# A change to a kernel

A Trainium2 kernel in raw Bass. Each change is traced through the code before it is run; then its result is given, and at the end why.

## The inputs

From the reference program:

~~~python
D_MODEL = 1024
BATCH = 1
SEQ = 256
DEPTH = 2
N_MIXERS = 2
DIFF_HEAD_DIM = 64
DIFF_HEADS = D_MODEL // (2 * DIFF_HEAD_DIM)
MOBA_HEAD_DIM = 64
MOBA_HEADS = D_MODEL // MOBA_HEAD_DIM
MOBA_BLOCK = 256
MOBA_TOPK = 3
Q_BLOCK = 128
MOBA_Q_CHUNK = 16
D_FF = 2816
N_EXPERTS = 8
TOP_K_EXPERTS = 2
D_EXPERT = 3584
NORM_EPS = 1e-6
SUBLN_EPS = 1e-5
N_DIFF_LAYERS = (DEPTH + 1) // 2
N_MOBA_LAYERS = DEPTH // 2
kernel_name = 'hybrid_diffattn_moba_moe_trunk'
_drawn_inputs = setup_inputs
def setup_inputs(seed: int = 0) -> dict:
    key = jax.random.key(seed)
    ks = jax.random.split(key, 18)
    D = D_MODEL
    nrm = jax.random.normal
    return {
        'x': nrm(ks[0], (BATCH, SEQ, D), jnp.float32),
        'norm_mix': 1.0 + 0.02 * nrm(ks[1], (DEPTH, D), jnp.float32),
        'norm_ffn': 1.0 + 0.02 * nrm(ks[2], (DEPTH, D), jnp.float32),
        'diff_w_qkv': nrm(ks[3], (N_DIFF_LAYERS, D, 3 * D), jnp.float32) * D ** -0.5,
        'diff_w_o': nrm(ks[4], (N_DIFF_LAYERS, D, D), jnp.float32) * D ** -0.5,
        'diff_lambda': 0.1 * nrm(ks[5], (N_DIFF_LAYERS, 4, DIFF_HEAD_DIM), jnp.float32),
        'diff_subln': 1.0 + 0.02 * nrm(ks[6], (N_DIFF_LAYERS, 2 * DIFF_HEAD_DIM), jnp.float32),
        'moba_w_qkv': nrm(ks[7], (N_MOBA_LAYERS, D, 3 * D), jnp.float32) * D ** -0.5,
        'moba_w_o': nrm(ks[8], (N_MOBA_LAYERS, D, D), jnp.float32) * D ** -0.5,
        'ffn_w_gate': nrm(ks[9], (N_DIFF_LAYERS, D, D_FF), jnp.float32) * D ** -0.5,
        'ffn_w_up': nrm(ks[10], (N_DIFF_LAYERS, D, D_FF), jnp.float32) * D ** -0.5,
        'ffn_w_down': nrm(ks[11], (N_DIFF_LAYERS, D_FF, D), jnp.float32) * D_FF ** -0.5,
        'moe_router': nrm(ks[12], (N_MOBA_LAYERS, D, N_EXPERTS), jnp.float32) * D ** -0.5,
        'moe_w_gate': nrm(ks[13], (N_MOBA_LAYERS, N_EXPERTS, D, D_EXPERT), jnp.float32) * D ** -0.5,
        'moe_w_up': nrm(ks[14], (N_MOBA_LAYERS, N_EXPERTS, D, D_EXPERT), jnp.float32) * D ** -0.5,
        'moe_w_down': nrm(ks[15], (N_MOBA_LAYERS, N_EXPERTS, D_EXPERT, D), jnp.float32) * D_EXPERT ** -0.5,
        'final_norm': 1.0 + 0.02 * nrm(ks[16], (D,), jnp.float32),
    }
def setup_inputs(seed=0):
    import zlib
    import numpy as np
    out = dict(_drawn_inputs(seed))
    spreads = {}
    factors = {}
    for name, (base, spread) in spreads.items():
        noise = np.random.default_rng([zlib.crc32(name.encode()), seed]).standard_normal(out[name].shape)
        drawn = base * np.exp(spread * noise) if base else spread * noise
        out[name] = __import__('jax').numpy.asarray(drawn.astype(out[name].dtype))
    for name, factor in factors.items():
        out[name] = (out[name] * factor).astype(out[name].dtype)
    return out
~~~

## The kernel

This version passes the check below. Parts that the changes do not touch are left out, as marked.

~~~python
import math
from contextlib import ExitStack
import numpy as np
import concourse.bass as bass
from concourse import mybir
F32 = mybir.dt.float32
F32R = mybir.dt.float32r
I32 = mybir.dt.int32
U32 = mybir.dt.uint32
ALU = mybir.AluOpType
ACT = mybir.ActivationFunctionType
AX = mybir.AxisListType
P = 128
GROUP = 512
RING = 7
HL = 6
AHEAD = 5
GS = 8
SLOT = GS * GROUP
POOL_EVERY = 4
POOL_GS = GS // POOL_EVERY
BIG = 1e30
def trunk(nc, x, norm_mix, norm_ffn, diff_w_qkv, diff_w_o, diff_lambda, diff_subln, moba_w_qkv, moba_w_o,
          ffn_w_gate, ffn_w_up, ffn_w_down, moe_router, moe_w_gate, moe_w_up, moe_w_down, final_norm, out):
    _, T, D = x.shape
    TB = T // P
    KD = D // P
    FF = ffn_w_gate.shape[2]
    E, DE = moe_w_gate.shape[1], moe_w_gate.shape[3]
    W = 512
    NF = -(-FF // W)
    NE = DE // W
    FBW = W // P
    PAIRS = D // P
    UNITS = PAIRS * TB
    EPS, SUB_EPS, SUB = 1e-6, 1e-5, 1.0 - (0.8 - 0.6 * math.exp(0.0))
    LAM_INIT = 0.8 - 0.6 * math.exp(0.0)
    SCALE = 64 ** -0.5
# ... lines 39 to 41 left out
    slots = []
    def cols(w, k, c, n):
        return w[0].rearrange("(k p) n -> p k n", p=P)[:, :, c:c + n]
    def rows(w, r, n):
        return w[0][r:r + n, :].rearrange("(g p) n -> p g n", p=P)
    first_slot = {}
    for layer, (wqkv, wo) in enumerate(((diff_w_qkv, diff_w_o), (moba_w_qkv, moba_w_o))):
# ... lines 49 to 67 left out
    NS = len(slots)
    first_group = [sum(g for _, g in slots[:s]) for s in range(NS + 1)]
    NG = first_group[NS]
    STEPS = UNITS + 2
    FILL = ([5, 3, 4, 3, 3, 3, 3, 3, 3, 2, 0, 0, 0, 1, 1, 1, 0, 0], [5, 3, 4, 3, 3, 3, 3, 3, 3, 2, 0, 0, 0, 1, 1, 1, 1, 1])
    LATE = 2
    HALF_BUILD = 12
    filled = [[first_group[first_slot["qkv", layer] + 2] + sum(FILL[layer][:t]) for t in range(STEPS + 1)]
              for layer in range(2)]
    ends = [[[s for s in range(first_slot["qkv", layer] + 2, first_slot["wo", layer])
              if filled[layer][t] < first_group[s + 1] <= filled[layer][t + 1]] for t in range(STEPS)]
            for layer in range(2)]
    assert all(filled[layer][11] == first_group[first_slot["wo", layer]] for layer in range(2))
    group_of = [(s, g) for s in range(NS) for g in range(slots[s][1])]
    by_pool = [g % POOL_EVERY == POOL_EVERY - 1 for _, g in group_of]
    pool_upto = [sum(by_pool[:n]) for n in range(NG + 1)]
    dve_upto = [n - pool_upto[n] for n in range(NG + 1)]
    item_slots = [("gate", 0), ("up", 0)]
    for c in range(1, NE):
        item_slots += [("gate", c), ("up", c), ("down", c - 1)]
    item_slots += [("down", NE - 1)]
    item_slot = {key: j for j, key in enumerate(item_slots)}
    IS = len(item_slots)
    IG = GS * IS
    LAST_TURN = GS * item_slot["down", NE - 2] + 4
    assert IS % RING == 0 and IG % HL == 0 and all(g == GS for _, g in slots[-RING:])
    with ExitStack() as ctx:
        def sb(name, shape, dt=F32, stack=ctx):
            return stack.enter_context(nc.sbuf_tensor(name, shape, dt))
        def sem(name):
            return ctx.enter_context(nc.semaphore(name))
        ring = sb("ring", [P, RING, SLOT])
        whi = sb("whi", [P, HL, GROUP], F32R)
        wlo = sb("wlo", [P, HL, GROUP], F32R)
        xhi = sb("xhi", [P, KD, T], F32R)
        xlo = sb("xlo", [P, KD, T], F32R)
        res = sb("res", [P, TB, D])
# ... lines 105 to 109 left out
        before = sb("before", [P, P])
# ... lines 111 to 138 left out
        hhi = sb("hhi", [P, FBW, T], F32R)
        hlo = sb("hlo", [P, FBW, T], F32R)
        ihi = sb("ihi", [P, KD, P], F32R)
        ilo = sb("ilo", [P, KD, P], F32R)
# ... lines 143 to 178 left out
        psA = ctx.enter_context(nc.psum_tensor("psA", [P, 2, W], F32))
        psB = ctx.enter_context(nc.psum_tensor("psB", [P, 2, W], F32))
        psY = ctx.enter_context(nc.psum_tensor("psY", [P, 4, W], F32))
# ... lines 182 to 186 left out
        first_half = sem("first_half")
        slot_full = [sem(f"slot_full{r}") for r in range(RING)]
        hi_done = sem("hi_done")
        lo_dve = sem("lo_dve")
        lo_pool = sem("lo_pool")
        group_used = sem("group_used")
        consts = sem("consts")
        gains_T = sem("gains_T")
# ... lines 195 to 252 left out
        def repeat(ap, dim, n):
            layout = [list(d) for d in ap.ap]
            return bass.AP(ap.tensor, ap.offset, layout[:dim] + [[0, n]] + layout[dim:])
        def row_part(t, tb, half):
            return t[:, :, :].rearrange("p k t -> p (k t)")[:, tb * D + half * W:tb * D + (half + 1) * W]
        def place_of(c):
            return slice(c % 2 * P, c % 2 * P + P)
        def flat(t, w):
            return t[:, :, :].rearrange("p b n -> p (b n)")[:, 0:w * TB]
        def hid_parts(c):
            if c % 2 == 0:
                return hhi, hlo
            return [t[:, :, :].rearrange("p (b a) n -> p b (a n)", a=2) for t in (ihi, ilo)]
        def f(ap):
            return ap.bitcast(F32)
        def ring_group(s, g):
            return ring[:, s % RING, g * GROUP:(g + 1) * GROUP]
        def wait_group(eng, n):
            if by_pool[n]:
                eng.wait_ge(lo_pool, pool_upto[n + 1])
            else:
                eng.wait_ge(lo_dve, dve_upto[n + 1])
        def n_items(eng):
            eng.wait_ge(table_set, 1)
            return eng.value_load(extra[0:1, 0:1], min_val=0, max_val=3) + E
        def slot_landed(i, j):
            r = (NS + j) % RING
            dense = sum(1 for s in range(NS) if s % RING == r)
            return i * (16 * IS // RING) + 16 * (dense + j // RING + 1)
        def used_at(i, m):
            return i * IG + (NG + m)
        def wait_item_group(eng, i, m):
            pool_m, rest = divmod(m, POOL_EVERY)
            if rest == POOL_EVERY - 1:
                eng.wait_ge(lo_pool, i * (IG // POOL_EVERY) + (pool_upto[NG] + pool_m + 1))
            else:
                eng.wait_ge(lo_dve, i * (IG - IG // POOL_EVERY) + (dve_upto[NG] + m - pool_m + 1))
        BUILDS = [("norm", 0), ("attn", 0), ("norm", 1), ("norm", 2), ("attn", 1), ("norm", 3)]
        ROWS_BEFORE = [0, 2, 4, 6, None, 8]
        GAIN_ROW = (0, 2 * KD, KD, 3 * KD)
        PARTS = [(half, tb) for half in range(2) for tb in range(TB)]
        ROWS_GAINED = 11
        def turned(b, q):
            if BUILDS[b][0] == "norm":
                return psY[:, q, :]
            return psA[:, q, :] if q < 2 else psY[:, q - 2, :]
        @block.sync
        def _(sp):
            for tb in range(TB):
                sp.dma_start(res[:, tb, :], x[0, tb * P:(tb + 1) * P, :]).then_inc(x_in[tb], 16)
            sp.dma_start(gain_rows[0:2 * KD, :], norm_mix.rearrange("l (k p) -> (l k) p", p=P)).then_inc(gains_in, 16)
            sp.dma_start(gain_rows[2 * KD:4 * KD, :], norm_ffn.rearrange("l (k p) -> (l k) p", p=P)).then_inc(gains_in, 16)
            sp.dma_start(gain_rows[4 * KD:4 * KD + 1, :], diff_subln[:, :]).then_inc(gains_in, 16)
            for s, (src, groups) in enumerate(slots):
                if s == 2:
                    sp.dma_start(lam, diff_lambda[0].partition_broadcast(P)).then_inc(lam_in, 16)
                    sp.dma_start(rt[:, :, :], moe_router[0].rearrange("(k p) e -> p k e", p=P)).then_inc(router_in, 16)
                if s >= RING:
                    n = first_group[s - RING + 1]
                    sp.wait_ge(lo_dve, dve_upto[n])
                    sp.wait_ge(lo_pool, pool_upto[n])
                dst = ring[:, s % RING, 0:groups * GROUP].rearrange("p (k n) -> p k n", n=src.shape[2])
                if s == 0:
                    sp.dma_start(dst[:, 0:KD // 2, :], src[:, 0:KD // 2, :]).then_inc(first_half, 16)
                    dst, src = dst[:, KD // 2:, :], src[:, KD // 2:, :]
                sp.dma_start(dst, src).then_inc(slot_full[s % RING], 16)
            dve_past = sp.alloc_register("dve_past")
            pool_past = sp.alloc_register("pool_past")
            sp.reg_mov(dve_past, dve_upto[NG] + (GS - POOL_GS) * (1 - RING))
            sp.reg_mov(pool_past, pool_upto[NG] + POOL_GS * (1 - RING))
            def load(r, dst, src):
                sp.wait_ge(lo_dve, dve_past)
                sp.wait_ge(lo_pool, pool_past)
                sp.dma_start(dst, src).then_inc(slot_full[r], 16)
                sp.reg_add(dve_past, dve_past, GS - POOL_GS)
                sp.reg_add(pool_past, pool_past, POOL_GS)
            def item(e):
                for j, (kind, c) in enumerate(item_slots):
                    r = (NS + j) % RING
                    if kind == "down":
                        src = moe_w_down[0][e, c * W:(c + 1) * W, :].rearrange("(g p) n -> p g n", p=P)
                    else:
                        w = moe_w_gate if kind == "gate" else moe_w_up
                        src = w[0][e, :, c * W:(c + 1) * W].rearrange("(k p) n -> p k n", p=P)
                    load(r, ring[:, r, :].rearrange("p (k n) -> p k n", n=src.shape[2]), src)
            with sp.Fori(0, E) as i:
                item(i)
            n = n_items(sp)
            with sp.If(n > E):
                with sp.Fori(E, n) as i:
                    e = sp.value_load(extra[0:1, bass.ds(i - (E - 1), 1)], min_val=0, max_val=E - 1)
                    item(e)
            r = NS % RING
            load(r, ring[:, r, 0:2], moe_w_down[0][0, 0:P, 0:2])
            for tb in range(TB):
                sp.wait_ge(out_rows, tb + 1)
                sp.dma_start(out[0, tb * P:(tb + 1) * P, :], rowbuf[:, tb, :]).then_inc(stored, 16)
            sp.wait_ge(stored, 16 * TB)
        @block.scalar
        def _(act):
            split = [0]
            def split_to(n):
                for m in range(split[0], min(n, NG)):
                    s, g = group_of[m]
                    if m == 0:
                        act.wait_ge(first_half, 16)
                    elif g == (0 if s else GS // 2):
                        act.wait_ge(slot_full[s % RING], 16 * (s // RING + 1))
                    if m >= HL:
                        act.wait_ge(group_used, m - HL + 1)
                    nc.scalar.copy(whi[:, m % HL, :], ring_group(s, g)).then_inc(hi_done, 1)
                split[0] = max(split[0], min(n, NG))
            def square_sums(norm):
                for part, (half, tb) in enumerate(PARTS):
                    if norm == 0:
                        act.wait_ge(x_in[tb], 16)
                    elif norm < 4:
                        act.wait_ge(res_done, 4 * (norm - 1) + part + 1)
                    else:
                        act.wait_ge(add_done, n * TB + (part + 1))
                    cs = slice(half * W, (half + 1) * W)
                    nc.scalar.activation(rowbuf[:, tb, cs], res[:, tb, cs], ACT.Square, scale=D ** -0.5,
                                         accum_out=ssq[:, norm, half, tb:tb + 1]).then_inc(ssq_done, 1)
            def build(b, first=0, last=KD // 2):
                kind, j = BUILDS[b]
                for q in range(first, last):
# ... lines 379 to 402 left out
            def copy_probT(layer, u):
                n = UNITS * layer + u
                blocks = (u % TB + 1) * (1 if layer == 0 else 2)
                act.wait_ge(probT_done, n + 1)
                if u >= 2:
                    act.wait_ge(pv_done, n - 1)
                nc.scalar.copy(probsT[:, u % 2, 0:blocks, :], psY[:, 2, 0:blocks * P]).then_inc(probT_out, 1)
            def head_square(u):
                pair, tb = u // TB, u % TB
                at = tb * (PAIRS // 2) + pair % (PAIRS // 2)
                act.wait_ge(o_done, u + 1)
                if u >= 1:
                    act.wait_ge(o_ssq, u)
                nc.scalar.activation(junk[:, :], rowbuf[:, tb, pair * P:(pair + 1) * P], ACT.Square,
                                     accum_out=head_ssq[:, pair // (PAIRS // 2), at:at + 1]).then_inc(o_ssq, 1)
# ... lines 418 to 433 left out
            for layer in range(2):
# ... lines 435 to 467 left out
                if layer == 0:
                    build(2)
                    for c in range(NF):
                        w = width[c]
                        split_to(first_group[gate_slot[c] + 1] + AHEAD)
                        act.wait_ge(group_used, first_group[gate_slot[c] + 1])
                        if c:
                            act.wait_ge(hlo_done, c)
# ... lines 476 to 480 left out
                        if c >= 2:
                            act.wait_ge(group_used, first_group[down_slot[c - 2] + 1])
                        nc.scalar.copy(flat(hid_parts(c)[0], w), flat(hidT, w)).then_inc(hhi_done, 1)
                    split_to(first_group[first_slot["qkv", 1]] + AHEAD)
            act.wait_ge(router_in, 16)
            nc.scalar.copy(rt_hi[:, :, :], rt[:, :, :]).then_inc(rt_split, 1)
            nc.scalar.copy(ident_r[:, :], ident[:, :])
            nc.scalar.copy(count[:, 0, :], ones[:, :])
            nc.scalar.copy(count[:, 1, :], before[:, :]).then_inc(count_set, 1)
            build(5)
            for half in range(2):
# ... lines 492 to 496 left out
                for tb in range(TB):
                    nc.scalar.copy(row_part(xhi, tb, half), rowbuf[:, tb, half * W:(half + 1) * W]).then_inc(rowhi_done, 1)
            def item_split(i, first, last):
                for m in range(first, last):
                    j, g = m // GS, m % GS
                    r = (NS + j) % RING
                    if g == 0:
                        act.wait_ge(slot_full[r], slot_landed(i, j))
                    act.wait_ge(group_used, used_at(i, m - HL + 1))
                    nc.scalar.copy(whi[:, (NG + m) % HL, :], ring[:, r, g * GROUP:(g + 1) * GROUP]).then_inc(hi_done, 1)
            def gather_hi(i, q):
                act.wait_ge(gather_mm, 2 * i + (q + 1))
                nc.scalar.copy(ihi[:, 4 * q:4 * q + 4, :], psY[:, 2 + q, :]).then_inc(ihi_done, 1)
            def hidden_hi(i, c):
                act.wait_ge(m_hidT, i * NE + (c + 1))
                nc.scalar.copy(hhi[:, :, place_of(c)], psB[:, 1, :].rearrange("p (b t) -> p b t", t=P)).then_inc(m_hhi, 1)
            nc.scalar.activation(small[:, 8:9], ones[:, 0:1], ACT.Silu)
            item_split(0, 0, AHEAD)
            gather_hi(0, 0)
            n = n_items(act)
            with act.Fori(0, n) as i:
                done = AHEAD
                for c in range(NE):
# ... lines 520 to 526 left out
                    if c:
                        hidden_hi(i, c - 1)
                    act.wait_ge(group_used, used_at(i, stop - AHEAD))
                    nc.scalar.activation(hid, psA[:, 0, :], ACT.Silu).then_inc(m_silu, 1)
                stop = LAST_TURN + AHEAD
# ... lines 532 to 544 left out
        def _(pool):
            links = [0]
            def link(ins):
                links[0] += 1
                ins.then_inc(chain_pool, 1)
                pool.wait_ge(chain_pool, links[0])
            def select(ap, fill, op, base, pattern, per_row):
                return nc.gpsimd.affine_select(out=ap, in_=ap, compare_op=op, fill=fill, base=base,
                                               pattern=pattern, channel_multiplier=per_row)
# ... lines 554 to 566 left out
                                allow_small_or_imprecise_dtypes=True))
            link(select(dist[:, 0:P], BIG, ALU.is_ge, 0, [[-1, P]], 1))
            select(dist[:, P:3 * P], BIG, ALU.is_ge, P, [[-1, T]], 1).then_inc(consts, 1)
            halved = [0]
            def halve_to(n):
                for m in range(halved[0], min(n, NG)):
                    if by_pool[m]:
                        s, g = group_of[m]
                        pool.wait_ge(hi_done, m + 1)
                        nc.gpsimd.tensor_tensor(wlo[:, m % HL, :], ring_group(s, g), f(whi[:, m % HL, :]),
                                                ALU.subtract).then_inc(lo_pool, 1)
                halved[0] = max(halved[0], min(n, NG))
            def root(norm):
                for tb in range(TB):
                    at = rstd[:, norm, tb:tb + 1]
                    pool.wait_ge(ssq_done, 4 * norm + PARTS.index((0, tb)) + 1)
                    link(nc.gpsimd.tensor_scalar(at, ssq[:, norm, 0, tb:tb + 1], EPS, None, ALU.add))
                    pool.wait_ge(ssq_done, 4 * norm + PARTS.index((1, tb)) + 1)
                    link(nc.gpsimd.tensor_tensor(at, at, ssq[:, norm, 1, tb:tb + 1], ALU.add))
                    nc.gpsimd.tensor_tensor(at, at, halfneg[:, 0:1], ALU.pow).then_inc(rstd_done, 1)
            root(0)
            for half in range(2):
                if half == 0:
                    halve_to(filled[0][UNITS // 2 + 2] + AHEAD)
                else:
                    halve_to(first_group[first_slot["wo", 0] + 1])
                pool.wait_ge(o_ssq, (half + 1) * UNITS // 2)
                at = head_rstd[:, half, :]
                link(nc.gpsimd.tensor_scalar(at, head_ssq[:, half, :], 1.0 / P, SUB_EPS, ALU.mult, ALU.add))
                nc.gpsimd.tensor_tensor(at, at, halfneg[:, 0:PAIRS], ALU.pow).then_inc(o_rstd, 1)
            halve_to(first_group[first_slot["ffn", 0]] + HL)
            root(1)
            halve_to(first_group[first_slot["qkv", 1]] + HL)
            root(2)
            halve_to(NG)
            root(3)
            nc.gpsimd.memset(f(pickT[:, :]), 0.0)
            nc.gpsimd.memset(f(yhi[:, :]), 0.0)
            nc.gpsimd.memset(f(ylo[:, :]), 0.0).then_inc(ylo_done, 2)
            for part, (half, tb) in enumerate(PARTS):
                pool.wait_ge(rowhi_done, part + 1)
                nc.gpsimd.tensor_tensor(row_part(xlo, tb, half), rowbuf[:, tb, half * W:(half + 1) * W],
                                        f(row_part(xhi, tb, half)), ALU.subtract).then_inc(rowlo_done, 1)
            n = n_items(pool)
            with pool.Fori(0, n) as i:
                for m in range(POOL_EVERY - 1, IG, POOL_EVERY):
                    j, g = m // GS, m % GS
                    pool.wait_ge(hi_done, used_at(i, m + 1))
                    nc.gpsimd.tensor_tensor(wlo[:, (NG + m) % HL, :], ring[:, (NS + j) % RING, g * GROUP:(g + 1) * GROUP],
                                            f(whi[:, (NG + m) % HL, :]), ALU.subtract).then_inc(lo_pool, 1)
            root(4)
        @block.vector
        def _(dve):
            links = [0]
            def link(ins):
                links[0] += 1
                ins.then_inc(chain_dve, 1)
                dve.wait_ge(chain_dve, links[0])
            halved = [0]
            def halve_to(n):
                for m in range(halved[0], min(n, NG)):
                    if not by_pool[m]:
                        s, g = group_of[m]
                        dve.wait_ge(hi_done, m + 1)
                        nc.vector.tensor_tensor(wlo[:, m % HL, :], ring_group(s, g), f(whi[:, m % HL, :]),
                                                ALU.subtract).then_inc(lo_dve, 1)
                halved[0] = max(halved[0], min(n, NG))
            def norm_diag(norm):
                for tb in range(TB):
                    dve.wait_ge(rstd_done, TB * norm + tb + 1)
                    nc.vector.tensor_scalar(rowbuf[:, tb, 0:P], ident[:, :], rstd[:, norm, tb:tb + 1], None,
                                            ALU.mult).then_inc(rows_done, 1)
            def build(b, first=0, last=KD // 2):
                kind, j = BUILDS[b]
                for q in range(first, last):
# ... lines 642 to 670 left out
            def combine(u):
                keys = (u % TB + 1) * P
                dve.wait_ge(exp_done, u + 1)
                link(nc.vector.reciprocal(prob_inv[:, 0, u, :], prob_sum[:, 0, u, :]))
                link(nc.vector.tensor_scalar(mix[:, u:u + 1], prob_sum[:, 0, u, 0:1], prob_inv[:, 0, u, 1:2],
                                             small[:, 4:5], ALU.mult, ALU.mult))
                nc.vector.scalar_tensor_tensor(
                    out=probs[:, u % 2, 0, 0:keys], in0=probs[:, u % 2, 1, 0:keys], scalar=mix[:, u:u + 1],
                    in1=probs[:, u % 2, 0, 0:keys], op0=ALU.mult, op1=ALU.add).then_inc(mixed, 1)
            def invert(u):
                dve.wait_ge(exp_done, UNITS + u + 1)
                nc.vector.reciprocal(prob_inv[:, 1, u, :], prob_sum[:, 1, u, :]).then_inc(mixed, 1)
# ... lines 683 to 694 left out
            def norm_heads(half):
                dve.wait_ge(o_rstd, half + 1)
                for tb in range(TB):
                    rows_ = rowbuf[:, tb, half * W:(half + 1) * W].rearrange("p (h d) -> p h d", d=P)
                    factor = head_rstd[:, half, tb * (PAIRS // 2):(tb + 1) * (PAIRS // 2)]
                    ins = nc.vector.tensor_tensor(rows_, rows_, repeat(factor, 2, P), ALU.mult)
                ins.then_inc(rows_done, 1)
            def update_residual(end, bank):
                halve_to(end + AHEAD - 1)
                for half in range(2):
                    dve.wait_ge(group_used, end - 1 + half)
                    for tb in range(TB):
                        r = res[:, tb, half * W:(half + 1) * W]
                        nc.vector.tensor_tensor(r, bank(tb, half), r, ALU.add).then_inc(res_done, 1)
# ... lines 709 to 786 left out
            def expert_rows(half):
                ws = slice(half * W, (half + 1) * W)
                for tb in range(TB):
                    ins = nc.vector.scalar_tensor_tensor(
                        out=rowbuf[:, tb, ws], in0=res[:, tb, ws], scalar=rstd[:, 3, tb:tb + 1], in1=gain[:, ws],
                        op0=ALU.mult, op1=ALU.mult)
                ins.then_inc(rows_done, 1)
# ... lines 794 to 805 left out
            link(ins)
            nc.vector.tensor_tensor(wtmp[:, 1, :], top[:, :, 1], top[:, :, 0], ALU.subtract).then_inc(wdiff, 1)
            link(nc.vector.tensor_copy(top_atf[:, :, :], top_at[:, :, :]))
            link(nc.vector.tensor_tensor(chosen[:, :, :, :], repeat(repeat(expert_no[:, :], 1, TB), 1, 2),
# ... lines 810 to 817 left out
            def first_one_hots(i):
                for tb in range(TB):
                    ins = nc.vector.tensor_scalar(eqA[:, tb, :], slotno[:, :], key[:, 0, tb:tb + 1], None, ALU.is_equal)
                ins.then_inc(pick_set, 1)
# ... lines 822 to 829 left out
                nc.vector.tensor_scalar(key[:, :, :], key[:, :, :], -float(P), None, ALU.add).then_inc(pick_set, 1)
                dve.wait_ge(pick_set, 3 * i + 3)
            def item_halve(i, first, last):
                for m in range(first, last):
                    if m % POOL_EVERY != POOL_EVERY - 1:
                        dve.wait_ge(hi_done, used_at(i, m + 1))
                        g = m % GS
                        nc.vector.tensor_tensor(
                            wlo[:, (NG + m) % HL, :], ring[:, (NS + m // GS) % RING, g * GROUP:(g + 1) * GROUP],
                            f(whi[:, (NG + m) % HL, :]), ALU.subtract).then_inc(lo_dve, 1)
            def gather_lo(i, q):
                dve.wait_ge(ihi_done, 2 * i + (q + 1))
                nc.vector.tensor_tensor(
                    ilo[:, 4 * q:4 * q + 4, :].rearrange("p k t -> p (k t)"), psY[:, 2 + q, :],
                    f(ihi[:, 4 * q:4 * q + 4, :]).rearrange("p k t -> p (k t)"), ALU.subtract).then_inc(ilo_done, 1)
            def hidden_lo(i, c):
                dve.wait_ge(m_hhi, i * NE + (c + 1))
                nc.vector.tensor_tensor(hlo[:, :, place_of(c)], psB[:, 1, :].rearrange("p (b t) -> p b t", t=P),
                                        f(hhi[:, :, place_of(c)]), ALU.subtract).then_inc(m_hlo, 1)
            def add_scattered(i, tb):
                dve.wait_ge(scatter_mm, TB * i + (tb + 1))
                r = res[:, tb, :]
                nc.vector.tensor_tensor(r, psY[:, 2:4, :].rearrange("p b n -> p (b n)"), r, ALU.add).then_inc(add_done, 1)
            first_one_hots(0)
            one_hots(0)
# ... lines 855 to 930 left out
        def _(pe):
            mm = nc.tensor.matmul
            def three(ps, xh, xl, wh, wl, start, stop, shared=False):
                mm(ps, xh, wh, start=start, stop=False, skip_group_check=shared)
                mm(ps, xh, wl, start=False, stop=False, skip_group_check=shared)
                return mm(ps, xl, wh, start=False, stop=stop, skip_group_check=shared)
            def build(b, first=0, last=KD // 2):
                kind, j = BUILDS[b]
                for q in range(first, last):
                    if b == 4:
                        pe.wait_ge(o_done, UNITS + (q // 2 + 1) * UNITS // 2)
                    elif kind == "attn":
                        pe.wait_ge(rows_done, ROWS_BEFORE[b] + q // 2 + 1)
# ... lines 944 to 953 left out
                    ins.then_inc(turn_done, 1)
            def cols_group(s, g, b, ps):
                n = first_group[s] + g
                wait_group(pe, n)
                pe.wait_ge(xlo_done, 4 * b + g // 2 + 1)
                for tb in range(TB):
                    xs = slice(tb * P, (tb + 1) * P)
                    ins = three(ps[:, tb, :], xhi[:, g, xs], xlo[:, g, xs], whi[:, n % HL, :], wlo[:, n % HL, :],
                                g == 0, g == KD - 1)
                ins.then_inc(group_used, 1)
            def turned_group(s, g, b, ps, w=W):
                n, per = first_group[s] + g, GROUP // w
                wait_group(pe, n)
                for kk in range(per):
                    k = per * g + kk
                    pe.wait_ge(xlo_done, 4 * b + k // 2 + 1)
                    for fb in range(w // P):
                        ws = slice(kk * w + fb * P, kk * w + (fb + 1) * P)
                        ins = three(ps[:, fb // 2, (fb % 2) * T:(fb % 2 + 1) * T], whi[:, n % HL, ws],
                                    wlo[:, n % HL, ws], xhi[:, k, :], xlo[:, k, :],
                                    k == 0 and fb % 2 == 0, k == KD - 1, shared=True)
                ins.then_inc(group_used, 1)
            def qkv_group(layer, j, g):
                if g == 0:
                    if j >= 2:
                        pe.wait_ge(qkv_done, 6 * layer + j - 1)
                    elif layer == 0:
                        pe.wait_ge(gains_set, 1)
                (cols_group if j % 3 == 2 else turned_group)(first_slot["qkv", layer] + j, g, 3 * layer,
                                                             psA if j % 2 == 0 else psB)
            def rows_group(s, g, left, outs, first, last):
                n, (k, half) = first_group[s] + g, divmod(g, 2)
                wait_group(pe, n)
                xh, xl = left(k)
                for tb in range(TB):
                    xs = slice(tb * P, (tb + 1) * P)
                    ins = three(outs[tb][:, half, :], xh[:, xs], xl[:, xs], whi[:, n % HL, :],
                                wlo[:, n % HL, :], first and k == 0, last and g >= slots[s][1] - 2)
                ins.then_inc(group_used, 1)
            def rows_slot(s, left, outs, first, last):
                for g in range(slots[s][1]):
                    rows_group(s, g, left, outs, first, last)
            def wo_group(layer, j, g):
                def attn_left(k):
                    if j == 0 and g == 0:
                        pe.wait_ge(xlo_done, 4 * (3 * layer + 1) + 2)
                    elif j == 1:
                        pe.wait_ge(xlo_done, 4 * (3 * layer + 1) + 2 + k // 2 + 1)
                    return xhi[:, 4 * j + k, :], xlo[:, 4 * j + k, :]
                rows_group(first_slot["wo", layer] + j, g, attn_left, (psA, psB), j == 0, j == 1)
            def fill(layer, first, last):
                for n in range(first, last):
                    s, g = group_of[n]
                    if s < first_slot["wo", layer]:
                        qkv_group(layer, s - first_slot["qkv", layer], g)
                    else:
                        wo_group(layer, s - first_slot["wo", layer], g)
# ... lines 1011 to 1120 left out
            def gather(i, q):
                pe.wait_ge(pick_set, 3 * i + 2)
                for k in range(4 * q, 4 * q + 4):
                    for tb in range(TB):
                        for part, rows_ in enumerate((rows_hi, rows_lo)):
                            ins = mm(psY[:, 2 + q, (k % 4) * P:(k % 4 + 1) * P],
                                     rows_[:, tb * D + k * P:tb * D + (k + 1) * P], pick[:, tb, :],
                                     start=tb == 0 and part == 0, stop=tb == TB - 1 and part == 1)
                ins.then_inc(gather_mm, 1)
# ... lines 1130 to 1140 left out
            def hidden_turn(i, c):
                pe.wait_ge(m_hid, i * NE + (c + 1))
                for fb in range(FBW):
                    ins = nc.tensor.transpose(psB[:, 1, fb * P:(fb + 1) * P], hid[:, fb * P:(fb + 1) * P], ident[:, :])
                ins.then_inc(m_hidT, 1)
            def item_slot_products(i, j):
# ... lines 1147 to 1150 left out
                    pe.wait_ge(m_hlo, i * NE + (c + 1))
                for g in range(GS):
                    m = GS * j + g
                    at = (NG + m) % HL
                    wait_item_group(pe, i, m)
                    if m == LAST_TURN:
                        hidden_turn(i, NE - 1)
                        gather(i + 1, 0)
# ... lines 1159 to 1161 left out
                        pe.wait_ge(ilo_done, 2 * i + 2)
                    if kind == "down":
                        k, half = divmod(g, 2)
                        ins = three(psY[:, half, :], hhi[:, k, place_of(c)], hlo[:, k, place_of(c)], whi[:, at, :], wlo[:, at, :],
                                    c == 0 and k == 0, c == NE - 1 and k == FBW - 1)
                    else:
                        ps = (psA if kind == "gate" else psB)[:, 0, :]
                        ins = three(ps, ihi[:, g, :], ilo[:, g, :], whi[:, at, :], wlo[:, at, :], g == 0, g == KD - 1)
                    ins.then_inc(group_used, 1)
            pe.wait_ge(rowlo_done, TB)
            gather(0, 0)
# ... lines 1173 to 1201 left out
_INS = ["x", "norm_mix", "norm_ffn", "diff_w_qkv", "diff_w_o", "diff_lambda", "diff_subln", "moba_w_qkv", "moba_w_o",
        "ffn_w_gate", "ffn_w_up", "ffn_w_down", "moe_router", "moe_w_gate", "moe_w_up", "moe_w_down", "final_norm"]
def kernel(**inputs):
# ... lines 1205 to 1208 left out
    for name in _INS:
        a = np.ascontiguousarray(inputs[name])
        arrays[f"in_{name}"] = a
        args.append(nc.dram_tensor(f"in_{name}", a.shape, mybir.dt.from_np(a.dtype), kind="ExternalInput").ap())
    args.append(nc.dram_tensor("out", inputs["x"].shape, F32, kind="ExternalOutput").ap())
# ... lines 1214 to 1216 left out
~~~

## The check

Each version is built for the chip and then run in the instruction-level simulator with its race detector on. The run must end, and the outputs must be finite and agree with the reference within bounds. A version can fail by a data race, a semaphore race, a deadlock, NaN or inf, wrong values, a read of memory that it has not written, or a refusal by the build. The simulator fills memory that was never written with NaN and refuses most reads of bytes that still belong to an earlier tile. The race detector takes semaphore waits and drains, with what follows from them, as order. Queue order serves between TensorE's matmuls and transposes, except in the row-tile case below; on another engine it does not order a compute instruction's write after an earlier compute instruction's read, whatever the distance. It also counts as data races, when nothing orders them, two engines on one PSUM bank and 32-partition quadrant, reads included; two matmuls from different row tiles of one tiling mode into one bank and quadrant; and two Pool instructions in which different Q7 cores both read or both write the same 16 partitions, the cores being counted from each operand's start partition. A wait on an engine's compute instruction covers its earlier compute instructions. Most reads of SBUF or PSUM bytes last written under another tensor's name are refused, padding included.

## Change 1, to the kernel above

~~~diff
--- before.py
+++ after.py
@@ -13,12 +13,10 @@
 P = 128
 GROUP = 512
 RING = 7
-HL = 6
-AHEAD = 5
+HL = 12
+AHEAD = 8
 GS = 8
 SLOT = GS * GROUP
-POOL_EVERY = 4
-POOL_GS = GS // POOL_EVERY
 BIG = 1e30
 def trunk(nc, x, norm_mix, norm_ffn, diff_w_qkv, diff_w_o, diff_lambda, diff_subln, moba_w_qkv, moba_w_o,
           ffn_w_gate, ffn_w_up, ffn_w_down, moe_router, moe_w_gate, moe_w_up, moe_w_down, final_norm, out):
@@ -79,9 +77,12 @@
             for layer in range(2)]
     assert all(filled[layer][11] == first_group[first_slot["wo", layer]] for layer in range(2))
     group_of = [(s, g) for s in range(NS) for g in range(slots[s][1])]
-    by_pool = [g % POOL_EVERY == POOL_EVERY - 1 for _, g in group_of]
-    pool_upto = [sum(by_pool[:n]) for n in range(NG + 1)]
-    dve_upto = [n - pool_upto[n] for n in range(NG + 1)]
+    single = first_group[first_slot["qkv", 0] + 1]
+    ffn_groups = range(first_group[first_slot["ffn", 0]], first_group[first_slot["qkv", 1]])
+    def hi_piece(m):
+        return 1 if m < single else 2
+    def lo_piece(m):
+        return 1 if m < single else 4 if m in ffn_groups else 2
     item_slots = [("gate", 0), ("up", 0)]
     for c in range(1, NE):
         item_slots += [("gate", c), ("up", c), ("down", c - 1)]
@@ -91,14 +92,17 @@
     IG = GS * IS
     LAST_TURN = GS * item_slot["down", NE - 2] + 4
     assert IS % RING == 0 and IG % HL == 0 and all(g == GS for _, g in slots[-RING:])
+    assert NG % 4 == 0 and all(g % 4 == 0 for _, g in slots)
     with ExitStack() as ctx:
         def sb(name, shape, dt=F32, stack=ctx):
             return stack.enter_context(nc.sbuf_tensor(name, shape, dt))
         def sem(name):
             return ctx.enter_context(nc.semaphore(name))
-        ring = sb("ring", [P, RING, SLOT])
+        raw = ExitStack()
+        ring = [sb(f"ring{r}", [P, SLOT], F32, raw) for r in range(RING)]
+        raw.close()
+        wlo = [sb(f"wlo{r}", [P, SLOT], F32R) for r in range(RING)]
         whi = sb("whi", [P, HL, GROUP], F32R)
-        wlo = sb("wlo", [P, HL, GROUP], F32R)
         xhi = sb("xhi", [P, KD, T], F32R)
         xlo = sb("xlo", [P, KD, T], F32R)
         res = sb("res", [P, TB, D])
@@ -187,8 +191,7 @@
         first_half = sem("first_half")
         slot_full = [sem(f"slot_full{r}") for r in range(RING)]
         hi_done = sem("hi_done")
-        lo_dve = sem("lo_dve")
-        lo_pool = sem("lo_pool")
+        lo_done = sem("lo_done")
         group_used = sem("group_used")
         consts = sem("consts")
         gains_T = sem("gains_T")
@@ -265,13 +268,12 @@
             return [t[:, :, :].rearrange("p (b a) n -> p b (a n)", a=2) for t in (ihi, ilo)]
         def f(ap):
             return ap.bitcast(F32)
-        def ring_group(s, g):
-            return ring[:, s % RING, g * GROUP:(g + 1) * GROUP]
-        def wait_group(eng, n):
-            if by_pool[n]:
-                eng.wait_ge(lo_pool, pool_upto[n + 1])
-            else:
-                eng.wait_ge(lo_dve, dve_upto[n + 1])
+        def part_of(t, s, g, size=1):
+            return t[s % RING][:, g * GROUP:(g + size) * GROUP]
+        def hi_of(m, size=1):
+            return whi[:, m % HL:m % HL + size, :].rearrange("p g n -> p (g n)")
+        def wlo_of(n):
+            return part_of(wlo, *group_of[n])
         def n_items(eng):
             eng.wait_ge(table_set, 1)
             return eng.value_load(extra[0:1, 0:1], min_val=0, max_val=3) + E
@@ -281,12 +283,6 @@
             return i * (16 * IS // RING) + 16 * (dense + j // RING + 1)
         def used_at(i, m):
             return i * IG + (NG + m)
-        def wait_item_group(eng, i, m):
-            pool_m, rest = divmod(m, POOL_EVERY)
-            if rest == POOL_EVERY - 1:
-                eng.wait_ge(lo_pool, i * (IG // POOL_EVERY) + (pool_upto[NG] + pool_m + 1))
-            else:
-                eng.wait_ge(lo_dve, i * (IG - IG // POOL_EVERY) + (dve_upto[NG] + m - pool_m + 1))
         BUILDS = [("norm", 0), ("attn", 0), ("norm", 1), ("norm", 2), ("attn", 1), ("norm", 3)]
         ROWS_BEFORE = [0, 2, 4, 6, None, 8]
         GAIN_ROW = (0, 2 * KD, KD, 3 * KD)
@@ -308,24 +304,18 @@
                     sp.dma_start(lam, diff_lambda[0].partition_broadcast(P)).then_inc(lam_in, 16)
                     sp.dma_start(rt[:, :, :], moe_router[0].rearrange("(k p) e -> p k e", p=P)).then_inc(router_in, 16)
                 if s >= RING:
-                    n = first_group[s - RING + 1]
-                    sp.wait_ge(lo_dve, dve_upto[n])
-                    sp.wait_ge(lo_pool, pool_upto[n])
-                dst = ring[:, s % RING, 0:groups * GROUP].rearrange("p (k n) -> p k n", n=src.shape[2])
+                    sp.wait_ge(group_used, first_group[s - RING + 1])
+                dst = ring[s % RING][:, 0:groups * GROUP].rearrange("p (k n) -> p k n", n=src.shape[2])
                 if s == 0:
                     sp.dma_start(dst[:, 0:KD // 2, :], src[:, 0:KD // 2, :]).then_inc(first_half, 16)
                     dst, src = dst[:, KD // 2:, :], src[:, KD // 2:, :]
                 sp.dma_start(dst, src).then_inc(slot_full[s % RING], 16)
-            dve_past = sp.alloc_register("dve_past")
-            pool_past = sp.alloc_register("pool_past")
-            sp.reg_mov(dve_past, dve_upto[NG] + (GS - POOL_GS) * (1 - RING))
-            sp.reg_mov(pool_past, pool_upto[NG] + POOL_GS * (1 - RING))
+            used_past = sp.alloc_register("used_past")
+            sp.reg_mov(used_past, NG + GS * (1 - RING))
             def load(r, dst, src):
-                sp.wait_ge(lo_dve, dve_past)
-                sp.wait_ge(lo_pool, pool_past)
+                sp.wait_ge(group_used, used_past)
                 sp.dma_start(dst, src).then_inc(slot_full[r], 16)
-                sp.reg_add(dve_past, dve_past, GS - POOL_GS)
-                sp.reg_add(pool_past, pool_past, POOL_GS)
+                sp.reg_add(used_past, used_past, GS)
             def item(e):
                 for j, (kind, c) in enumerate(item_slots):
                     r = (NS + j) % RING
@@ -334,7 +324,7 @@
                     else:
                         w = moe_w_gate if kind == "gate" else moe_w_up
                         src = w[0][e, :, c * W:(c + 1) * W].rearrange("(k p) n -> p k n", p=P)
-                    load(r, ring[:, r, :].rearrange("p (k n) -> p k n", n=src.shape[2]), src)
+                    load(r, ring[r][:, :].rearrange("p (k n) -> p k n", n=src.shape[2]), src)
             with sp.Fori(0, E) as i:
                 item(i)
             n = n_items(sp)
@@ -343,7 +333,7 @@
                     e = sp.value_load(extra[0:1, bass.ds(i - (E - 1), 1)], min_val=0, max_val=E - 1)
                     item(e)
             r = NS % RING
-            load(r, ring[:, r, 0:2], moe_w_down[0][0, 0:P, 0:2])
+            load(r, ring[r][:, 0:2], moe_w_down[0][0, 0:P, 0:2])
             for tb in range(TB):
                 sp.wait_ge(out_rows, tb + 1)
                 sp.dma_start(out[0, tb * P:(tb + 1) * P, :], rowbuf[:, tb, :]).then_inc(stored, 16)
@@ -352,16 +342,18 @@
         def _(act):
             split = [0]
             def split_to(n):
-                for m in range(split[0], min(n, NG)):
+                n = min(-(-n // lo_piece(n)) * lo_piece(n), NG)
+                while split[0] < n:
+                    m, size = split[0], hi_piece(split[0])
                     s, g = group_of[m]
                     if m == 0:
                         act.wait_ge(first_half, 16)
                     elif g == (0 if s else GS // 2):
                         act.wait_ge(slot_full[s % RING], 16 * (s // RING + 1))
                     if m >= HL:
-                        act.wait_ge(group_used, m - HL + 1)
-                    nc.scalar.copy(whi[:, m % HL, :], ring_group(s, g)).then_inc(hi_done, 1)
-                split[0] = max(split[0], min(n, NG))
+                        act.wait_ge(group_used, m + size - HL)
+                    nc.scalar.copy(hi_of(m, size), part_of(ring, s, g, size)).then_inc(hi_done, size)
+                    split[0] += size
             def square_sums(norm):
                 for part, (half, tb) in enumerate(PARTS):
                     if norm == 0:
@@ -497,13 +489,12 @@
                 for tb in range(TB):
                     nc.scalar.copy(row_part(xhi, tb, half), rowbuf[:, tb, half * W:(half + 1) * W]).then_inc(rowhi_done, 1)
             def item_split(i, first, last):
-                for m in range(first, last):
+                for m in range(first, last, 2):
                     j, g = m // GS, m % GS
-                    r = (NS + j) % RING
                     if g == 0:
-                        act.wait_ge(slot_full[r], slot_landed(i, j))
-                    act.wait_ge(group_used, used_at(i, m - HL + 1))
-                    nc.scalar.copy(whi[:, (NG + m) % HL, :], ring[:, r, g * GROUP:(g + 1) * GROUP]).then_inc(hi_done, 1)
+                        act.wait_ge(slot_full[(NS + j) % RING], slot_landed(i, j))
+                    act.wait_ge(group_used, used_at(i, m + 2 - HL))
+                    nc.scalar.copy(hi_of(NG + m, 2), part_of(ring, NS + j, g, 2)).then_inc(hi_done, 2)
             def gather_hi(i, q):
                 act.wait_ge(gather_mm, 2 * i + (q + 1))
                 nc.scalar.copy(ihi[:, 4 * q:4 * q + 4, :], psY[:, 2 + q, :]).then_inc(ihi_done, 1)
@@ -567,15 +558,6 @@
                                 allow_small_or_imprecise_dtypes=True))
             link(select(dist[:, 0:P], BIG, ALU.is_ge, 0, [[-1, P]], 1))
             select(dist[:, P:3 * P], BIG, ALU.is_ge, P, [[-1, T]], 1).then_inc(consts, 1)
-            halved = [0]
-            def halve_to(n):
-                for m in range(halved[0], min(n, NG)):
-                    if by_pool[m]:
-                        s, g = group_of[m]
-                        pool.wait_ge(hi_done, m + 1)
-                        nc.gpsimd.tensor_tensor(wlo[:, m % HL, :], ring_group(s, g), f(whi[:, m % HL, :]),
-                                                ALU.subtract).then_inc(lo_pool, 1)
-                halved[0] = max(halved[0], min(n, NG))
             def root(norm):
                 for tb in range(TB):
                     at = rstd[:, norm, tb:tb + 1]
@@ -586,19 +568,12 @@
                     nc.gpsimd.tensor_tensor(at, at, halfneg[:, 0:1], ALU.pow).then_inc(rstd_done, 1)
             root(0)
             for half in range(2):
-                if half == 0:
-                    halve_to(filled[0][UNITS // 2 + 2] + AHEAD)
-                else:
-                    halve_to(first_group[first_slot["wo", 0] + 1])
                 pool.wait_ge(o_ssq, (half + 1) * UNITS // 2)
                 at = head_rstd[:, half, :]
                 link(nc.gpsimd.tensor_scalar(at, head_ssq[:, half, :], 1.0 / P, SUB_EPS, ALU.mult, ALU.add))
                 nc.gpsimd.tensor_tensor(at, at, halfneg[:, 0:PAIRS], ALU.pow).then_inc(o_rstd, 1)
-            halve_to(first_group[first_slot["ffn", 0]] + HL)
             root(1)
-            halve_to(first_group[first_slot["qkv", 1]] + HL)
             root(2)
-            halve_to(NG)
             root(3)
             nc.gpsimd.memset(f(pickT[:, :]), 0.0)
             nc.gpsimd.memset(f(yhi[:, :]), 0.0)
@@ -607,13 +582,6 @@
                 pool.wait_ge(rowhi_done, part + 1)
                 nc.gpsimd.tensor_tensor(row_part(xlo, tb, half), rowbuf[:, tb, half * W:(half + 1) * W],
                                         f(row_part(xhi, tb, half)), ALU.subtract).then_inc(rowlo_done, 1)
-            n = n_items(pool)
-            with pool.Fori(0, n) as i:
-                for m in range(POOL_EVERY - 1, IG, POOL_EVERY):
-                    j, g = m // GS, m % GS
-                    pool.wait_ge(hi_done, used_at(i, m + 1))
-                    nc.gpsimd.tensor_tensor(wlo[:, (NG + m) % HL, :], ring[:, (NS + j) % RING, g * GROUP:(g + 1) * GROUP],
-                                            f(whi[:, (NG + m) % HL, :]), ALU.subtract).then_inc(lo_pool, 1)
             root(4)
         @block.vector
         def _(dve):
@@ -624,13 +592,14 @@
                 dve.wait_ge(chain_dve, links[0])
             halved = [0]
             def halve_to(n):
-                for m in range(halved[0], min(n, NG)):
-                    if not by_pool[m]:
-                        s, g = group_of[m]
-                        dve.wait_ge(hi_done, m + 1)
-                        nc.vector.tensor_tensor(wlo[:, m % HL, :], ring_group(s, g), f(whi[:, m % HL, :]),
-                                                ALU.subtract).then_inc(lo_dve, 1)
-                halved[0] = max(halved[0], min(n, NG))
+                n = min(-(-n // lo_piece(n)) * lo_piece(n), NG)
+                while halved[0] < n:
+                    m, size = halved[0], lo_piece(halved[0])
+                    s, g = group_of[m]
+                    dve.wait_ge(hi_done, m + size)
+                    nc.vector.tensor_tensor(part_of(wlo, s, g, size), part_of(ring, s, g, size), f(hi_of(m, size)),
+                                            ALU.subtract).then_inc(lo_done, size)
+                    halved[0] += size
             def norm_diag(norm):
                 for tb in range(TB):
                     dve.wait_ge(rstd_done, TB * norm + tb + 1)
@@ -830,13 +799,11 @@
                 nc.vector.tensor_scalar(key[:, :, :], key[:, :, :], -float(P), None, ALU.add).then_inc(pick_set, 1)
                 dve.wait_ge(pick_set, 3 * i + 3)
             def item_halve(i, first, last):
-                for m in range(first, last):
-                    if m % POOL_EVERY != POOL_EVERY - 1:
-                        dve.wait_ge(hi_done, used_at(i, m + 1))
-                        g = m % GS
-                        nc.vector.tensor_tensor(
-                            wlo[:, (NG + m) % HL, :], ring[:, (NS + m // GS) % RING, g * GROUP:(g + 1) * GROUP],
-                            f(whi[:, (NG + m) % HL, :]), ALU.subtract).then_inc(lo_dve, 1)
+                for m in range(first, last, 4):
+                    j, g = m // GS, m % GS
+                    dve.wait_ge(hi_done, used_at(i, m + 4))
+                    nc.vector.tensor_tensor(part_of(wlo, NS + j, g, 4), part_of(ring, NS + j, g, 4),
+                                            f(hi_of(NG + m, 4)), ALU.subtract).then_inc(lo_done, 4)
             def gather_lo(i, q):
                 dve.wait_ge(ihi_done, 2 * i + (q + 1))
                 nc.vector.tensor_tensor(
@@ -954,23 +921,22 @@
                     ins.then_inc(turn_done, 1)
             def cols_group(s, g, b, ps):
                 n = first_group[s] + g
-                wait_group(pe, n)
+                pe.wait_ge(lo_done, n + 1)
                 pe.wait_ge(xlo_done, 4 * b + g // 2 + 1)
                 for tb in range(TB):
                     xs = slice(tb * P, (tb + 1) * P)
-                    ins = three(ps[:, tb, :], xhi[:, g, xs], xlo[:, g, xs], whi[:, n % HL, :], wlo[:, n % HL, :],
+                    ins = three(ps[:, tb, :], xhi[:, g, xs], xlo[:, g, xs], hi_of(n), wlo_of(n),
                                 g == 0, g == KD - 1)
                 ins.then_inc(group_used, 1)
             def turned_group(s, g, b, ps, w=W):
                 n, per = first_group[s] + g, GROUP // w
-                wait_group(pe, n)
+                pe.wait_ge(lo_done, n + 1)
                 for kk in range(per):
                     k = per * g + kk
                     pe.wait_ge(xlo_done, 4 * b + k // 2 + 1)
                     for fb in range(w // P):
                         ws = slice(kk * w + fb * P, kk * w + (fb + 1) * P)
-                        ins = three(ps[:, fb // 2, (fb % 2) * T:(fb % 2 + 1) * T], whi[:, n % HL, ws],
-                                    wlo[:, n % HL, ws], xhi[:, k, :], xlo[:, k, :],
+                        ins = three(ps[:, fb // 2, (fb % 2) * T:(fb % 2 + 1) * T], hi_of(n)[:, ws], wlo_of(n)[:, ws], xhi[:, k, :], xlo[:, k, :],
                                     k == 0 and fb % 2 == 0, k == KD - 1, shared=True)
                 ins.then_inc(group_used, 1)
             def qkv_group(layer, j, g):
@@ -983,12 +949,11 @@
                                                              psA if j % 2 == 0 else psB)
             def rows_group(s, g, left, outs, first, last):
                 n, (k, half) = first_group[s] + g, divmod(g, 2)
-                wait_group(pe, n)
+                pe.wait_ge(lo_done, n + 1)
                 xh, xl = left(k)
                 for tb in range(TB):
                     xs = slice(tb * P, (tb + 1) * P)
-                    ins = three(outs[tb][:, half, :], xh[:, xs], xl[:, xs], whi[:, n % HL, :],
-                                wlo[:, n % HL, :], first and k == 0, last and g >= slots[s][1] - 2)
+                    ins = three(outs[tb][:, half, :], xh[:, xs], xl[:, xs], hi_of(n), wlo_of(n), first and k == 0, last and g >= slots[s][1] - 2)
                 ins.then_inc(group_used, 1)
             def rows_slot(s, left, outs, first, last):
                 for g in range(slots[s][1]):
@@ -1151,8 +1116,9 @@
                     pe.wait_ge(m_hlo, i * NE + (c + 1))
                 for g in range(GS):
                     m = GS * j + g
-                    at = (NG + m) % HL
-                    wait_item_group(pe, i, m)
+                    wh, wl = hi_of(NG + m), part_of(wlo, NS + j, g)
+                    if m % 4 == 0:
+                        pe.wait_ge(lo_done, used_at(i, m + 4))
                     if m == LAST_TURN:
                         hidden_turn(i, NE - 1)
                         gather(i + 1, 0)
@@ -1162,11 +1128,11 @@
                         pe.wait_ge(ilo_done, 2 * i + 2)
                     if kind == "down":
                         k, half = divmod(g, 2)
-                        ins = three(psY[:, half, :], hhi[:, k, place_of(c)], hlo[:, k, place_of(c)], whi[:, at, :], wlo[:, at, :],
+                        ins = three(psY[:, half, :], hhi[:, k, place_of(c)], hlo[:, k, place_of(c)], wh, wl,
                                     c == 0 and k == 0, c == NE - 1 and k == FBW - 1)
                     else:
                         ps = (psA if kind == "gate" else psB)[:, 0, :]
-                        ins = three(ps, ihi[:, g, :], ilo[:, g, :], whi[:, at, :], wlo[:, at, :], g == 0, g == KD - 1)
+                        ins = three(ps, ihi[:, g, :], ilo[:, g, :], wh, wl, g == 0, g == KD - 1)
                     ins.then_inc(group_used, 1)
             pe.wait_ge(rowlo_done, TB)
             gather(0, 0)
~~~

### Trace

1. Diff, in order.
- Constants: `HL` 6 to 12, `AHEAD` 5 to 8; `POOL_EVERY` and `POOL_GS` go.
- `by_pool`, `pool_upto`, `dve_upto` go; `single`, `ffn_groups`, `hi_piece`, `lo_piece` arrive, with an assert on NG and slot sizes.
- Buffers: `ring` becomes seven tensors on a stack `raw` that is closed at once; seven `wlo{r}` tensors follow; `whi` has 12 places.
- Semaphores: `lo_dve` and `lo_pool` become `lo_done`.
- Helpers: `part_of`, `hi_of`, `wlo_of`; `wait_group` and `wait_item_group` go.
- SP: refills wait on `group_used`; one register `used_past`; the last load targets `ring[r][:, 0:2]`.
- ACT: `split_to` and `item_split` copy pieces of 1 or 2 groups.
- Pool: all halving goes.
- DVE: `halve_to` and `item_halve` take pieces of 1, 2 or 4, writing `wlo`.
- PE: waits on `lo_done`, operands through the helpers.

2. Numbers. Each qkv has 6 slots of 8 groups and wo has 2 of 8, if the left-out slot lines follow the shapes: 64 groups a layer. The FFN has five chunks of 24 and one 256-wide chunk of 12, so 132. NG = 64+132+64 = 260 and NS = 34. NE = 7, IS = 21, IG = 168. 168 % 12 = 0, 260 % 4 = 0, and every slot has 4 or 8 groups, so the asserts hold.

3. Space. Before: ring 112 KiB, `whi` 12, `wlo` 12, total 136 KiB per partition. After, with `wlo{r}` taking the freed range of `ring{r}`: 112 + 24 = 136 KiB. No growth. Each `wlo{r}` has the size of `ring{r}` and the same order, so each pair names the same bytes.

4. Does a piece wrap in `whi`? Pieces of 4 in the FFN start at 64, 68 and so on: 64 % 12 = 4, next 8, next 0. In items (260+0) % 12 = 8, covering 8 to 11, then 0. Pieces of 2 start even. None crosses 12, and none crosses a slot, since 4 divides each slot. Slot 0 uses pieces of 1, so g = 4 still meets its `slot_full` wait.

5. Does the rounding deadlock? `split_to(X+8)` rounds to at most X+11, and the last piece waits `group_used >= m + size - HL`, at most X-1. The old form for X+5 waited at m = X+4 for X-1. The slack is no worse. `update_residual` with an `end` divisible by 4 halves to end+7, rounded to end+8, which ACT's matching target also reaches. A target of 57+8 = 65 lies in the FFN, rounds to 68 and needs 56 used. No cycle in the printed calls. Left-out calls cannot be checked.

6. In-place order. ACT waits for the DMA, copies the piece, and increments `hi_done` by its size. DVE waits `hi_done >= m + size`, so ACT's reads of those ring bytes are complete before `wlo` overwrites them. The DVE operands have equal patterns, so each element is read at the place it is written. PE waits `lo_done >= n+1`, whose only incrementer is DVE, and this also covers `whi`. Could a refill overtake PE? Slot s waits `group_used >= first_group[s-RING+1]`, meaning every group of slot s-7 is consumed. For items, `used_past` starts at 260 - 48 = 212: the last seven slots have 56 groups and start at 204, so 212 means the first of them is consumed. It then rises by 8 a slot. These orders close.

7. Item waits. PE at m % 4 == 0 waits for i*168 + 260 + m + 4; the DVE total after that piece is the same. For the last piece, m = 164, item 0: 428 = 260 + 168. `LAST_TURN` = 8*19+4 = 156, and `stop` = 164, even, so pieces of 2 fit. The left-out calls of `item_halve` decide alignment there; nothing is assumed.

8. Removed Pool work: the Pool's `lo_pool` increments go together with their PE and SP waits in the printed code. `root` and the `rowlo_done` work keep their own semaphores. `n_items(pool)` goes with its loop. Operand legality: DVE reads and writes SBUF only, and ACT's copy of 1024 columns is two-dimensional on both sides. Fine.

9. Names. Every byte of a slot is now last written under `wlo{r}` once halved. A later read under `ring{r}` needs a DMA over those bytes first. In dense slots the DMA writes `0:groups * GROUP`, exactly what is split. In items it writes the whole slot. Both close.

10. What of the last load, `load(r, ring[r][:, 0:2], ...)`, with r = 34 % 7 = 6? It increments `slot_full[6]` after the final item. Who waits on it? ACT calls `item_split(0, 0, AHEAD)` ahead of the loop, and each trip starts at `done = AHEAD`, so each trip must split groups 0 to 7 of item i+1 before it ends. PE likewise calls `gather(i + 1, 0)` unconditionally. On the last trip this is an item past the end, with `slot_landed(n, 0)` met by the two-column load. The exact call lies in the left-out lines after `stop = LAST_TURN + AHEAD`, but `done = AHEAD` and this load leave little other reading.

11. What do those splits read? `part_of(ring, NS, 0, 2)` is `ring6` columns 0 to 1023. The DMA wrote only columns 0 and 1. Slot 6 was last filled for real at j = 14, since (34+14) % 7 = 6. Its eight groups were then halved in place, so columns 2 to 4095 were last written as `wlo6`. `used_past` makes the load wait for their consumption, so that write is certain. In the old kernel `ring` had its own bytes, still carrying DMA data under its own name, and the surplus read was harmless. Now the ACT copy reads `ring6` bytes last written under another tensor's name, which the check refuses. No wait or refill restores them.

12. Weighing. Piece sizes, counts, refill order and the in-place subtraction close. The surplus look-ahead split after the last item meets bytes belonging to `wlo6`, on every schedule. The forecast is a refused read late in the run, with some doubt left by the unseen end of the ACT loop.

Verdict before the run: it reads memory that it has not written, or goes out of bounds (chance of passing: 13 in 100).

### Result

The version read memory that it had not written, or went out of bounds.

~~~text
RuntimeError: Attempt to read data for sbuf tensor ring6 (id: 12) accessed memory that's potentially conflicting with
  - wlo6 (line 98, 
~~~

## Trying a fix

Step 11 found this fault: the message's `ring6` and `wlo6` are slot 34 % 7, where the last load renews two columns of 4096; the message is cut after `line 98`. The load must cover all eight groups (`AHEAD = 8`), with real weights, under the ring's name.

~~~diff
--- before.py
+++ after.py
@@ -334,5 +334,6 @@
                     item(e)
             r = NS % RING
-            load(r, ring[r][:, 0:2], moe_w_down[0][0, 0:P, 0:2])
+            load(r, ring[r][:, :].rearrange("p (k n) -> p k n", n=W),
+                 moe_w_gate[0][0, :, 0:W].rearrange("(k p) n -> p k n", p=P))
             for tb in range(TB):
                 sp.wait_ge(out_rows, tb + 1)
~~~

The final DMA now rewrites all 4096 columns of `ring6` before the surplus split, which waits on `slot_full[6]`. Its wait is unchanged and already covers the last use of that slot, and it still adds 16, so no count or space total moves. The shapes match those of a gate load. The risk is a fault hidden behind this one, in the unseen calls of `item_halve`; reaching the last look-ahead makes that unlikely. Chance of passing: 86 in 100.

The patched version passed the check.

The run confirms that the patch cures the refused read and that the longer load brought no second fault; the patched version was not run on a chip. It gives up nothing of the change, and the last DMA now moves 4096 columns instead of two. The cause's "with real weights" asks for more than is needed: the surplus values serve no item. "must cover all eight groups" rests on the final `item_split` call, a left-out line.

## Why change 1 failed

The deciding rule comes from the check's text: most reads of SBUF or PSUM bytes last written under another tensor's name are refused, and this ACT copy's read is one of them. Before the change, `ring` shared no bytes with `wlo`, so the surplus split read bytes that DMAs had written under its own name, and the two-column load only had to raise the semaphore.

By the printed code a chip would not be harmed: the DMA and in-place write are ordered by waits, and the surplus pieces belong to an item beyond n. The patch therefore changes no value that an output needs; it makes the surplus read one that the check accepts. The end of the loops is left out, and a chip was not run.

The trace in hindsight. The forecast was right. Steps 10 and 11 decided it and hold. The message bears out the reading that step 10 inferred from `done = AHEAD`, since the final `item_split` call is left out, and the passing run agrees with it. The message does not settle the alignment of the left-out `item_halve` calls (step 7) or the slot list assumed in step 2; the pass of the patched version is consistent with both, without showing those lines. Recounted and right: `used_past` = 212, `LAST_TURN` = 156, last real fill at j = 14, and, with the slot list of step 2, NG = 260 and NS = 34.

To carry over. When a buffer is made to share bytes with the result computed from it, check every read of the old name, above all look-ahead reads past the last item, for a write under that name of every byte it reads since the last overwrite under the other name; under this check, a stub load that raises the semaphore but writes fewer bytes than are read no longer suffices.
